# A change to a kernel

A Trainium2 kernel in Tile for eight cores. Each change is traced through the code before it is run; then its result is given, and at the end why.

## The inputs

From the reference program:

~~~python
D_MODEL = 1024
BATCH = 1
SEQ = 1024
DEPTH = 1
D_CONV = D_MODEL // 2
CONV_WIDTH = 31
M_INNER = D_MODEL // 2
M_HEADS = 4
M_HEAD_DIM = M_INNER // M_HEADS
QK_CONV_WIDTH = 4
CHUNK = 64
N_GROUPS = 4
E_PER_GROUP = 8
N_EXPERTS = N_GROUPS * E_PER_GROUP
TOP_K = 2
D_EXPERT = D_MODEL // 2
EXPERT_ROWS = 128
RMS_EPS = 1e-6
LN_EPS = 1e-5
IN_WIDTHS = (D_CONV, D_CONV, M_INNER, M_INNER, M_INNER, M_INNER, M_HEADS, M_HEADS, D_MODEL, D_MODEL)
D_IN = 2 * D_CONV + 4 * M_INNER + 2 * M_HEADS + 2 * D_MODEL
kernel_name = "hybrid_conformer_mlstm_hmoe_adaln"
_drawn_inputs = setup_float32
def setup_float32(seed: int = 0) -> dict:
    key = jax.random.key(0)
    ks = jax.random.split(key, 32)
    L, D = DEPTH, D_MODEL
    def nrm(k, shape, scale):
        return jax.random.normal(k, shape, jnp.float32) * scale
    b_if = jnp.concatenate([
        nrm(ks[6], (L, M_HEADS), 0.1),
        jnp.linspace(3.0, 6.0, M_HEADS, dtype=jnp.float32)[None, :] + nrm(ks[7], (L, M_HEADS), 0.1)], axis=-1)
    return {
        "x": nrm(ks[0], (BATCH, SEQ, D), 1.0),
        "c": nrm(ks[1], (BATCH, D), 1.0),
        "w_ada": nrm(ks[2], (L, D, 6 * D), 0.5 * D ** -0.5),
        "b_ada": nrm(ks[3], (L, 6 * D), 0.02),
        "g_norm1": 1.0 + nrm(ks[4], (L, D), 0.02),
        "w_in": nrm(ks[5], (L, D, D_IN), D ** -0.5),
        "b_if": b_if,
        "conv_dw_w": nrm(ks[8], (L, CONV_WIDTH, D_CONV), CONV_WIDTH ** -0.5),
        "conv_dw_b": nrm(ks[9], (L, D_CONV), 0.02),
        "conv_ln_g": 1.0 + nrm(ks[10], (L, D_CONV), 0.02),
        "conv_ln_b": nrm(ks[11], (L, D_CONV), 0.02),
        "w_conv_out": nrm(ks[12], (L, D_CONV, D), D_CONV ** -0.5),
        "qk_conv_w": nrm(ks[13], (L, QK_CONV_WIDTH, 2 * M_INNER), QK_CONV_WIDTH ** -0.5),
        "qk_conv_b": nrm(ks[14], (L, 2 * M_INNER), 0.02),
        "m_norm_g": 1.0 + nrm(ks[15], (L, M_INNER), 0.02),
        "w_m_out": nrm(ks[16], (L, M_INNER, D), M_INNER ** -0.5),
        "w_out": nrm(ks[17], (L, D, D), D ** -0.5),
        "g_norm2": 1.0 + nrm(ks[18], (L, D), 0.02),
        "w_rg": nrm(ks[19], (L, D, N_GROUPS), D ** -0.5),
        "b_rg": nrm(ks[20], (L, N_GROUPS), 0.01),
        "w_re": nrm(ks[21], (L, D, N_EXPERTS), D ** -0.5),
        "b_re": nrm(ks[22], (L, N_EXPERTS), 0.01),
        "w_e_gate": nrm(ks[23], (L, N_EXPERTS, D, D_EXPERT), D ** -0.5),
        "w_e_up": nrm(ks[24], (L, N_EXPERTS, D, D_EXPERT), D ** -0.5),
        "w_e_down": nrm(ks[25], (L, N_EXPERTS, D_EXPERT, D), D_EXPERT ** -0.5),
        "g_final": 1.0 + nrm(ks[26], (D,), 0.02),
    }
def setup_float32(seed=0):
    import zlib
    import numpy as np
    out = dict(_drawn_inputs(seed))
    spreads = {}
    factors = {'b_ada': 2.913,
     'g_norm1': 8.0,
     'conv_dw_b': 8.0,
     'conv_ln_g': 8.0,
     'conv_ln_b': 8.0,
     'qk_conv_b': 8.0,
     'm_norm_g': 8.0,
     'g_norm2': 5.55,
     'b_rg': 8.0,
     'b_re': 8.0,
     'g_final': 2.8}
    for name, (base, spread) in spreads.items():
        noise = np.random.default_rng([zlib.crc32(name.encode()), seed]).standard_normal(out[name].shape)
        drawn = base * np.exp(spread * noise) if base else spread * noise
        out[name] = __import__('jax').numpy.asarray(drawn.astype(out[name].dtype))
    for name, factor in factors.items():
        out[name] = (out[name] * factor).astype(out[name].dtype)
    return out
def setup_inputs():
    return {k: jnp.asarray(v).astype(jnp.bfloat16) for k, v in setup_float32(0).items()}
~~~

## The kernel

This version passes the check below. Parts that the changes do not touch are left out, as marked.

~~~python
import numpy as np
import concourse.bass as bass
from concourse import mybir
RG = [list(range(8))]
NEG = -1.0e30
NP = 2
def input_shard_spec():
    A = ("core_a", "core_b", "hbm")
    return {
        "w_ada": (None, None, A),
        "w_e_gate": (None, A, None, None),
        "w_e_up": (None, A, None, None),
        "w_e_down": (None, A, None, None),
    }
def _const_table():
    t = np.zeros((128, 384), np.float32)
    p = np.arange(128)
    t[:, 0:128] = np.eye(128)
    t[:, 128:256] = (p[:, None] <= p[None, :])
    t[:, 256:384] = (p[:, None] < p[None, :])
    return t
def _core_table():
# ... lines 23 to 38 left out
def kernel(tc, ins, outs):
    nc = tc.nc
    bf, f32, f16, fr = (mybir.dt.bfloat16, mybir.dt.float32, mybir.dt.float16, mybir.dt.float32r)
    i32, u32 = mybir.dt.int32, mybir.dt.uint32
    AF, OP, AX = mybir.ActivationFunctionType, mybir.AluOpType, mybir.AxisListType
    V, S, G, T = nc.vector, nc.scalar, nc.gpsimd, nc.tensor
    ds = bass.ds
    ctab = nc.inline_tensor(_const_table(), name="ctab")
    ptab = nc.inline_tensor(_core_table(), name="ptab")
    pid = nc.sync.partition_id()
    head = (pid >> 1).with_bounds(min_val=0, max_val=3)
    x, w_in = ins["x"], ins["w_in"]
    def bcast(ap, n):
        return ap.unsqueeze(len(ap.shape)).to_broadcast(list(ap.shape) + [n])
    def exch(o, i, pat, kind, **kw):
        with tc.collective(replica_groups=RG, shared_outs=[o], sems=1) as cc:
            (r,) = cc.sems
            inc = cc.remote_dma_broadcast_einops(o, i, remote_sem=r, **{kind: pat}, **kw)
            cc.wait_inc(r, inc, acquire=[o])
    with (
        tc.sbuf_pool(name="keep", bufs=1) as K,
        tc.psum_pool(name="ps", bufs=8) as PS,
        tc.tile_pool(name="dr", bufs=1, space=bass.MemoryType.DRAM) as DR,
    ):
        def ps(shape, dt, name):
            return PS.tile(shape, dt, name=name, tag="b")
        A = tc.sbuf_pool(name="pa", bufs=1)
        PA = A.__enter__()
        X_ = tc.sbuf_pool(name="px", bufs=1)
        PX = X_.__enter__()
        rows = PA.tile([128, 128], bf, name="rows")
        V.memset(rows[:], 0.0)
        def ld(dst, src, eng=None):
            return (eng or nc.sync).dma_start(out=dst, in_=src)
        r128 = lambda ap: ap.rearrange("(k p) -> k p", p=128)
        ld(rows[0:8, :], r128(ins["c"][0]))
        ct = K.tile([128, 384], f32, name="ct")
        ld(ct[:], ctab[:, :])
        wada = PX.tile([128, 8, 768], bf, name="wada")
# ... lines 78 to 90 left out
        pt = K.tile([128, 784], f32, name="pt")
        ld(pt[:], ptab[:, :, :][ds(pid, 1)].rearrange("o p f -> (o p) f"))
        dww = PA.tile([128, 64], bf, name="dww")
# ... lines 94 to 96 left out
        bif8 = PA.tile([128, 8], bf, name="bif8")
        ld(bif8[:], ins["b_if"][0:1, :].to_broadcast([128, 8]), nc.scalar)
        brt = PA.tile([128, 36], bf, name="brt")
        ld(brt[:, 0:4], ins["b_rg"][0:1, :].to_broadcast([128, 4]), nc.scalar)
        ld(brt[:, 4:36], ins["b_re"][0:1, :].to_broadcast([128, 32]), nc.scalar)
        xt = PX.tile([128, 8, 1024], bf, name="xt")
        for j in range(8):
            ld(xt[:, j, :], x[0][128 * j:128 * j + 128, :], nc.scalar if j % 2 else nc.sync)
        wr = PX.tile([128, 8, 840], bf, name="wr")
# ... lines 106 to 111 left out
        xo = K.tile([128, 1024], bf, name="xo")
        ld(xo[:], x[0][ds(pid * 128, 128), :])
        wrt_b = PA.tile([128, 8, 36], bf, name="wrt_b")
        ld(wrt_b[:, :, 0:4], ins["w_rg"][0].rearrange("(k p) c -> p k c", p=128))
        ld(wrt_b[:, :, 4:36], ins["w_re"][0].rearrange("(k p) c -> p k c", p=128))
        idf, tri, stri = ct[:, 0:128], ct[:, 128:256], ct[:, 256:384]
        idb = K.tile([128, 128], bf, name="idb")
        V.tensor_copy(idb[:], idf)
        ones_f = K.tile([128, 128], f32, name="ones_f")
        V.memset(ones_f[:], 1.0)
        nhf = K.tile([128, 8], f32, name="nhf")
        V.memset(nhf[:], -0.5)
        def rsq(out, ms, n=1):
            G.tensor_tensor(out, ms, nhf[:, 0:n], op=OP.pow)
        ones_r = K.tile([128, 128], fr, name="ones_r")
# ... lines 127 to 129 left out
        cols = K.tile([128, 128], f32, name="cols")
        V.tensor_copy(cols[:], pr[:])
        sc = PA.tile([128, 8], f32, name="sc")
        th = PA.tile([128, 8], f32, name="th")
# ... lines 134 to 136 left out
        cs = PA.tile([128, 8, 2], f16, name="cs")
        V.tensor_copy(cs[:, :, 0], sc[:])
        V.tensor_tensor(cs[:, :, 1], sc[:], cs[:, :, 0], op=OP.subtract)
        pm = ps([128, 6, 2], f32, "pm")
# ... lines 141 to 143 left out
        msend = K.tile([128, 6], f32, name="msend")
        mt = PA.tile([128, 6, 2], f32, name="mt")
        V.tensor_copy(mt[:], pm[:])
        V.tensor_tensor(msend[:], mt[:, :, 0], mt[:, :, 1], op=OP.add)
        mall = K.tile([128, 8, 6], f32, name="mall")
        exch(mall[:], msend[:], "R p f -> S p R f", "repeat")
        mod = K.tile([128, 48], f32, name="mod")
        V.tensor_tensor(mod[:], mall[:].rearrange("p r f -> p (r f)"), cols[:, 16:64], op=OP.add)
        bc = K.tile([128, 5, 8], f32, name="bc")
        a1 = K.tile([128, 8], f32, name="a1")
        V.scalar_tensor_tensor(a1[:], mod[:, 8:16], 1.0, cols[:, 8:16], op0=OP.add, op1=OP.mult)
        sh16 = K.tile([128, 8], f16, name="sh16")
# ... lines 156 to 161 left out
        ss = PA.tile([128, 8], f32, name="ss")
        junk = PX.tile([128, 1024], bf, name="junk")
        xT = PX.tile([128, 8, 1024], fr, name="xT")
# ... lines 165 to 170 left out
        ms = PA.tile([128, 8], f32, name="ms")
        V.tensor_scalar(ms[:], ss[:], 1.0 / 1024, 1e-6, op0=OP.mult, op1=OP.add)
        rstd = K.tile([128, 8], f32, name="rstd")
        rsq(rstd[:], ms[:], 8)
        std = PA.tile([128, 8], f32, name="std")
        V.tensor_tensor(std[:], ms[:], rstd[:], op=OP.mult)
        V.tensor_scalar(std[:], std[:], 1.0 / 128, None, op0=OP.mult)
        rbc = K.tile([128, 1024], f32, name="rbc")
        stdr = PX.tile([128, 1024], fr, name="stdr")
        for h in range(2):
            p1 = ps([128, 512], f32, "p1")
            p2 = ps([128, 512], f32, "p2")
            for j4 in range(4):
                j = 4 * h + j4
                dg = PA.tile([128, 128], f32, name="dg", bufs=2)
                V.tensor_scalar(dg[:], idf, rstd[:, j:j + 1], None, op0=OP.mult)
                T.matmul(p1[:, 128 * j4:128 * j4 + 128], ones_f[:], dg[:], start=True, stop=True)
                dr = PA.tile([128, 128], fr, name="dr", bufs=2)
# ... lines 189 to 192 left out
        wc = PX.tile([128, 8, 512], fr, name="wc")
        wt = PX.tile([128, 8, 452], fr, name="wt")
# ... lines 195 to 201 left out
        ifm = PA.tile([128, 8, 2, 4], f32, name="ifm")
        V.tensor_tensor(ifm[:], wr[:, :, 832:840].rearrange("p k (a b) -> p k a b", a=2),
                        pt[:, 4:12].rearrange("p (a b) -> p a b", a=2).unsqueeze(1).to_broadcast([128, 8, 2, 4]), op=OP.mult)
        ifs = PA.tile([128, 8, 2], f32, name="ifs")
        V.tensor_reduce(ifs[:], ifm[:], axis=AX.X, op=OP.add)
        ifb = PA.tile([128, 8, 2], bf, name="ifb")
# ... lines 208 to 211 left out
        shc = PX.tile([128, 512], fr, name="shc")
        sht = PX.tile([128, 452], fr, name="sht")
# ... lines 214 to 232 left out
        for g in range(2):
            raw = PA.tile([128, 1032], f16, name=f"raw{g}")
# ... lines 235 to 242 left out
        vt = K.tile([128, 8, 130], fr, name="vt")
        cst = K.tile([128, 2], f32, name="cst")
# ... lines 245 to 247 left out
        gsend = PA.tile([128, 8, 320], f16, name="gsend")
        ift = PA.tile([128, 8, 4], f32, name="ift")
        rhalf = PA.tile([128, 8], f32, name="rhalf")
# ... lines 251 to 259 left out
        grcv = K.tile([128, 8, 320], f16, name="grcv")
        exch(grcv[:], gsend[:], "R p S f -> S p R f", "rearrange")
        U = PA.tile([128, 1064], f16, name="U")
        V.memset(U[:, 0:33], 0.0)
        for h in range(2):
# ... lines 265 to 271 left out
            tb = PA.tile([128, 512], f32, name="tb", bufs=2)
            ta = PA.tile([128, 512], f32, name="ta", bufs=2)
# ... lines 274 to 279 left out
        Y_ = tc.sbuf_pool(name="py", bufs=1)
        PY = Y_.__enter__()
        pw = ps([128, 32], f32, "pw")
        dw2 = PY.tile([32, 128], bf, name="dw2")
        V.tensor_copy(dw2[:].rearrange("p (d c) -> p d c", d=2), dww[0:32, :].unsqueeze(1).to_broadcast([32, 2, 64]))
        T.matmul(pw[:], dw2[:], idb[0:32, 0:32], start=True, stop=True)
        wl = PY.tile([128, 32], f32, name="wl")
        V.tensor_scalar(wl[:], pw[:], 0.5, None, op0=OP.mult)
        wp = PY.tile([128, 16], f32, name="wp")
# ... lines 289 to 293 left out
        D = PY.tile([128, 16, 64], f16, name="D")
        G.tensor_tensor(D[0:64], idf[0:64, 0:64].unsqueeze(1).to_broadcast([64, 16, 64]), bcast(wp[0:64, :], 64), op=OP.mult)
        G.tensor_tensor(D[64:128], idf[64:128, 64:128].unsqueeze(1).to_broadcast([64, 16, 64]), bcast(wp[64:128, :], 64), op=OP.mult)
        onesb = PY.tile([128, 128], bf, name="onesb")
        V.memset(onesb[:], 1.0)
        bdw = PY.tile([128, 64], bf, name="bdw")
        V.memset(bdw[:], 0.0)
        ld(bdw[0:1, :], ins["conv_dw_b"][0].rearrange("(o c) -> o c", o=1)[:, ds(pid * 64, 64)])
        csend = PY.tile([128, 8, 64], f32, name="csend")
# ... lines 303 to 309 left out
        crcv = K.tile([128, 8, 64], f32, name="crcv")
        exch(crcv[:], csend[:], "R p S f -> S p R f", "rearrange")
        qT = K.tile([128, 512], f16, name="qT")
        kT = K.tile([128, 1024], f16, name="kT")
        for g in range(2):
            dq = PY.tile([128, 4, 128], f16, name="dq", bufs=2)
            G.tensor_tensor(dq[:], idf.unsqueeze(1).to_broadcast([128, 4, 128]), bcast(cols[:, 78 + 4 * g:82 + 4 * g], 128), op=OP.mult)
            for h in range(2):
# ... lines 318 to 322 left out
                else:
                    qs = PY.tile([128, 2, 2, 128], f32, name="qs", bufs=2)
                    S.activation(qs[:].rearrange("p a b c -> p (a b c)"), pq[:], AF.Silu, bias=cols[:, 76:77])
                    q0 = PY.tile([128, 2, 128], f32, name="q0", bufs=2)
# ... lines 327 to 329 left out
        bsel = PY.tile([128, 2, 4], f32, name="bsel")
        V.tensor_tensor(bsel[:], bif8[:].rearrange("p (a b) -> p a b", a=2), pt[:, 4:12].rearrange("p (a b) -> p a b", a=2), op=OP.mult)
        bia = PY.tile([128, 2], f32, name="bia")
        V.tensor_reduce(bia[:], bsel[:], axis=AX.X, op=OP.add)
        ig = PY.tile([128, 2, 8], f32, name="ig")
        V.tensor_tensor(ig[:].rearrange("p a j -> p j a"), ift[:, :, 0:2], ift[:, :, 2:4], op=OP.add)
        V.tensor_tensor(ig[:], ig[:], bcast(bia[:], 8), op=OP.add)
        ab = PY.tile([128, 8], f32, name="ab")
# ... lines 338 to 340 left out
        lf = PY.tile([128, 8], f32, name="lf")
# ... lines 342 to 345 left out
        Fs = PY.tile([8, 256], f32, name="Fs")
# ... lines 347 to 349 left out
        off = PY.tile([8, 1], f32, name="off")
        V.tensor_copy(off[:], po[:])
        F = PY.tile([8, 128], f32, name="F")
        V.tensor_scalar(F[:], Fs[:, 0:128], off[:], None, op0=OP.add)
        gr = PY.tile([8, 128], f32, name="gr")
        V.tensor_tensor(gr[:], Fs[:, 128:256], F[:], op=OP.subtract)
        cm = PY.tile([8, 128], f32, name="cm")
# ... lines 357 to 359 left out
        tm = PY.tile([8, 8], f32, name="tm")
        V.tensor_tensor(tm[:], ptm[:], tri[0:8, 0:8], op=OP.mult)
        tms = PY.tile([8, 8], f32, name="tms")
        sl = PY.tile([8, 8], f32, name="sl")
        V.tensor_scalar(sl[:], tri[0:8, 0:8], -1.0, 1.0, op0=OP.mult, op1=OP.add)
        V.tensor_tensor(tms[:], ptm[:], sl[:], op=OP.mult)
        pmx = PY.tile([8, 1], f32, name="pmx")
        V.tensor_reduce(pmx[:], tms[:], axis=AX.X, op=OP.max)
        nM = PY.tile([8, 128], f32, name="nM")
        V.tensor_scalar(nM[:], cm[:], pmx[:], -1.0, op0=OP.max, op1=OP.mult)
        nmt = PY.tile([8, 128], f32, name="nmt")
# ... lines 371 to 374 left out
        nmb = PY.tile([128, 512], f32, name="nmb")
# ... lines 376 to 379 left out
        gc = PY.tile([128, 12], f32, name="gc")
        V.tensor_copy(gc[:], pgc[:, 0:12])
        flo = PY.tile([128, 4], f32, name="flo")
        S.activation(flo[:], gc[:, 8:12], AF.Exp)
        dgA = PY.tile([128, 2, 512], f32, name="dgA")
# ... lines 385 to 387 left out
        P = PY.tile([128, 8, 512], fr, name="P")
        for s in range(8):
            i0 = s // 2
            n = 512 - 128 * i0
            pS = ps([128, 512], f32, "pS")
            T.matmul(pS[:, 0:n], kT[:, 128 * s:128 * s + 128], qT[:, 128 * i0:512], start=True, stop=True)
            E = PY.tile([128, 512], f32, name="E", bufs=3)
# ... lines 395 to 397 left out
            V.tensor_tensor(P[:, s, 0:n], pS[:, 0:n], E[:, 0:n], op=OP.mult)
        hs_ = PY.tile([128, 8, 128], f32, name="hs_")
        pav = [ps([128, 2, 130], f32, "pav") for _ in range(2)]
        for i in range(4):
            for s in range(2 * i + 2):
                o = 128 * (i - s // 2)
                T.matmul(pav[i // 2][:, i % 2, :], P[:, s, o:o + 128], vt[:, s, :], start=s == 0, stop=s == 2 * i + 1)
        den = PY.tile([128, 4], f32, name="den")
# ... lines 406 to 410 left out
        dpar = PY.tile([128, 2, 4], f32, name="dpar")
# ... lines 412 to 416 left out
        hrcv = K.tile([128, 8, 128], f32, name="hrcv")
        exch(hrcv[:], hs_[:], "R p S f -> S p R f", "rearrange")
        wrt = K.tile([128, 8, 36], f32, name="wrt")
        G.tensor_copy(wrt[:], wrt_b[:])
        brf = K.tile([128, 36], f32, name="brf")
# ... lines 422 to 424 left out
        B_ = tc.sbuf_pool(name="pb", bufs=1)
        PB = B_.__enter__()
        wfr = {}
        for nm, kt in (("w_conv_out", 4), ("w_m_out", 4), ("w_out", 8)):
            t = PB.tile([128, kt, 1024], fr, name="fr_" + nm)
            wfr[nm] = t
            src = ins[nm][0].rearrange("(k p) c -> p k c", p=128)
            for k in range(0, kt, 2):
                st = PB.tile([128, 2, 1024], bf, name="stg", bufs=2)
                ld(st[:], src[:, k:k + 2, :])
                G.tensor_copy(t[:, k:k + 2, :], st[:])
        rowt = PB.tile([128, 5, 1024], f32, name="rowt")
        for m in range(5):
            for h in range(2):
                pb = ps([128, 512], f32, "pb")
# ... lines 440 to 442 left out
                (S.copy if h else V.tensor_copy)(rowt[:, m, 512 * h:512 * h + 512], pb[:])
        def layer_stats(src, n, out, name):
            st = PB.tile([128, 6], f32, name="bn" + name, bufs=2)
            V.bn_stats(st[:], src)
            V.bn_aggr(out, st[:])
        mv = PB.tile([128, 2], f32, name="mv")
        layer_stats(crcv[:].rearrange("p r c -> p (r c)"), 512, mv[:], "c")
        rs = PB.tile([128, 1], f32, name="rs")
        V.tensor_scalar(rs[:], mv[:, 1:2], 1e-5, None, op0=OP.add)
        rsq(rs[:], rs[:])
        un = PB.tile([128, 512], f32, name="un")
        V.tensor_scalar(un[:], crcv[:].rearrange("p r c -> p (r c)"), mv[:, 0:1], rs[:], op0=OP.subtract, op1=OP.mult)
        pu = ps([128, 4, 128], f32, "pu")
        uT = PB.tile([128, 4, 128], fr, name="uT")
# ... lines 457 to 460 left out
        hm = PB.tile([128, 4, 128], f32, name="hm")
        hv = hrcv[:].rearrange("p (h a) c -> p h a c", a=2)
        V.tensor_tensor(hm[:], hv[:, :, 0, :], hv[:, :, 1, :], op=OP.add)
        mh = PB.tile([128, 4, 2], f32, name="mh")
        for h in range(4):
            layer_stats(hm[:, h, :], 128, mh[:, h, :], "h")
        rh = PB.tile([128, 4], f32, name="rh")
# ... lines 468 to 471 left out
        ho = PB.tile([128, 512], f32, name="ho")
# ... lines 473 to 475 left out
        hT = PB.tile([128, 4, 128], fr, name="hT")
        for k in range(4):
            T.transpose(ph[:, k, :], ho[:, 128 * k:128 * k + 128], idf)
        mg5 = PB.tile([128, 4], f32, name="mg5")
        V.tensor_scalar(mg5[:], cols[:, 72:76], 0.5, None, op0=OP.mult)
        V.tensor_tensor(hT[:], ph[:], bcast(mg5[:], 128), op=OP.mult)
        mg = PB.tile([128, 1024], f32, name="mg")
        for h in range(2):
# ... lines 484 to 487 left out
            t1 = PB.tile([128, 512], f32, name="t1", bufs=2)
# ... lines 489 to 493 left out
            t2 = PB.tile([128, 512], f32, name="t2", bufs=2)
# ... lines 495 to 497 left out
        mT = PB.tile([128, 8, 128], fr, name="mT")
# ... lines 499 to 503 left out
        x1 = K.tile([128, 1024], f32, name="x1")
        for h in range(2):
            hs = slice(512 * h, 512 * h + 512)
            py = ps([128, 512], f32, "py")
# ... lines 508 to 511 left out
        s2 = PB.tile([128, 1], f32, name="s2")
        jk = PB.tile([128, 1024], bf, name="jk")
# ... lines 514 to 516 left out
        h2 = PB.tile([128, 1024], f32, name="h2")
        V.scalar_tensor_tensor(h2[:], x1[:], s2[:], rowt[:, 1, :], op0=OP.mult, op1=OP.mult)
        V.tensor_tensor(h2[:], h2[:], rowt[:, 2, :], op=OP.add)
        h2b = PB.tile([128, 1024], bf, name="h2b")
        V.tensor_copy(h2b[:], h2[:])
        h2all = DR.tile([1024, 1024], bf, name="h2all")
        exch(h2all[:], h2b[:], "R p f -> S (R p) f", "repeat")
        h2T = PB.tile([128, 8, 128], f32, name="h2T")
# ... lines 525 to 532 left out
        lg = PB.tile([128, 36], f32, name="lg")
        V.tensor_tensor(lg[:], pl[:], brf[:], op=OP.add)
        gm = PB.tile([128, 1], f32, name="gm")
        V.tensor_reduce(gm[:], lg[:, 0:4], axis=AX.X, op=OP.max)
        oh = PB.tile([128, 4], f32, name="oh")
        V.tensor_scalar(oh[:], lg[:, 0:4], gm[:], None, op0=OP.is_equal)
        tg = PB.tile([128, 4], f32, name="tg")
        V.tensor_scalar(tg[:], lg[:, 0:4], gm[:], None, op0=OP.subtract)
        S.activation(tg[:], tg[:], AF.Tanh, scale=0.5)
        tq = PB.tile([128, 4], f32, name="tq")
# ... lines 543 to 545 left out
        pg = PB.tile([128, 1], f32, name="pg")
        V.tensor_reduce(pg[:], tg[:], axis=AX.X, op=OP.add)
        V.reciprocal(pg[:], pg[:])
        pen = PB.tile([128, 4], f32, name="pen")
        V.tensor_scalar(pen[:], oh[:], -1.0, -NEG, op0=OP.add, op1=OP.mult)
        lm = PB.tile([128, 4, 8], f32, name="lm")
# ... lines 552 to 554 left out
        m8 = PB.tile([128, 8], f32, name="m8")
        V.max(m8[:], lmf)
        dd = PB.tile([128, 2], f32, name="dd")
# ... lines 558 to 562 left out
        e1 = PB.tile([128, 32], f32, name="e1")
        e2 = PB.tile([128, 32], f32, name="e2")
        V.tensor_scalar(e1[:], lmf, m8[:, 0:1], dd[:, 0:1], op0=OP.is_equal, op1=OP.mult)
        V.tensor_scalar(e2[:], lmf, m8[:, 1:2], dd[:, 1:2], op0=OP.is_equal, op1=OP.mult)
        rsend = PB.tile([128, 8, 4], f32, name="rsend")
        V.tensor_tensor(rsend[:].rearrange("p s e -> p (s e)"), e1[:], e2[:], op=OP.add)
        rw = K.tile([128, 8, 4], f32, name="rw")
        exch(rw[:], rsend[:], "R p S f -> S p R f", "rearrange")
        gtb = K.tile([128, 2, 1024], f32, name="gtb")
        G.tensor_copy(gtb[:], rowt[:, 3:5, :])
        B_.__exit__(None, None, None)
        C_ = tc.sbuf_pool(name="pc", bufs=1)
        PC = C_.__enter__()
        iot = PC.tile([128, 1024], f32, name="iot")
        G.iota(iot[:], pattern=[[1, 1024]], base=0, channel_multiplier=0, allow_small_or_imprecise_dtypes=True)
        tokv = PC.tile([128, 8, 2], f32, name="tokv")
        G.iota(tokv[:, :, 0], pattern=[[1, 8]], base=0, channel_multiplier=0, allow_small_or_imprecise_dtypes=True)
        G.iota(tokv[:, :, 1], pattern=[[0, 8]], base=0, channel_multiplier=1, allow_small_or_imprecise_dtypes=True)
        ind = PC.tile([128, 8, 4], f32, name="ind")
        V.tensor_scalar(ind[:], rw[:], 0.0, None, op0=OP.is_gt)
        ce = PC.tile([128, 8, 4], f32, name="ce")
        V.memset(ce[:, 0, :], 0.0)
        for j in range(1, 8):
            V.tensor_tensor(ce[:, j, :], ce[:, j - 1, :], ind[:, j - 1, :], op=OP.add)
        prk = ps([128, 32], f32, "prk")
        T.matmul(prk[:], stri, ind[:].rearrange("p j e -> p (j e)"), start=True, stop=False)
        T.matmul(prk[:], ones_f[:], ce[:].rearrange("p j e -> p (j e)"), start=False, stop=True)
        rk = PC.tile([128, 32], f32, name="rk")
        V.scalar_tensor_tensor(rk[:], prk[:], 1.0, ind[:].rearrange("p j e -> p (j e)"), op0=OP.add, op1=OP.mult)
        V.tensor_scalar(rk[:], rk[:], -1.0, None, op0=OP.add)
        tw = PC.tile([128, 8, 4, 4], bf, name="tw")
        V.tensor_copy(tw[:, :, :, 0:2], tokv[:].unsqueeze(2).to_broadcast([128, 8, 4, 2]))
        V.tensor_copy(tw[:, :, :, 2], rw[:])
        V.tensor_tensor(tw[:, :, :, 3], rw[:], tw[:, :, :, 2], op=OP.subtract)
        NE = 4 * NP
        wts = []
        for e in range(4):
            wg = PC.tile([128, 8, 512], bf, name="wg", bufs=2)
            ld(wg[:], ins["w_e_gate"][0, e].rearrange("(k p) f -> p k f", p=128))
            wu = PC.tile([128, 8, 512], bf, name="wu", bufs=2)
            ld(wu[:], ins["w_e_up"][0, e].rearrange("(k p) f -> p k f", p=128))
            wd = PC.tile([128, 4, 1024], bf, name="wd", bufs=2)
            ld(wd[:], ins["w_e_down"][0, e].rearrange("(k p) f -> p k f", p=128))
            wts.append((wg, wu, wd))
        ys = PC.tile([128, NE, 1024], bf, name="ys")
        sct = PC.tile([128, NE, 1024], bf, name="sct")
        for e in range(4):
            wg, wu, wd = wts[e]
            for b in range(NP):
                q = e * NP + b
                oh_ = PC.tile([128, 8, 128], bf, name="oh_", bufs=2)
                for j in range(8):
                    V.tensor_scalar(oh_[:, j, :], iot[:, 128 * b:128 * b + 128], rk[:, 4 * j + e:4 * j + e + 1], None, op0=OP.is_equal)
                pid_ = ps([128, 4], f32, "pid_")
                for j in range(8):
                    T.matmul(pid_[:], oh_[:, j, :], tw[:, j, e, :], start=j == 0, stop=j == 7)
                sl4 = PC.tile([128, 4], f32, name="sl4", bufs=2)
                V.tensor_copy(sl4[:], pid_[:])
                idx = PC.tile([128, 2], f32, name="idx", bufs=2)
                V.scalar_tensor_tensor(idx[:, 0:1], sl4[:, 0:1], 128.0, sl4[:, 1:2], op0=OP.mult, op1=OP.add)
                V.tensor_tensor(idx[:, 1:2], sl4[:, 2:3], sl4[:, 3:4], op=OP.add)
                iu = PC.tile([128, 1], u32, name="iu", bufs=2)
                V.tensor_copy(iu[:], idx[:, 0:1])
                V.tensor_scalar(sct[:, q, :], iot[:], idx[:, 0:1], None, op0=OP.is_equal)
                xg = PC.tile([128, 1024], bf, name="xg", bufs=2)
                G.indirect_dma_start(out=xg[:], out_offset=None, in_=h2all[:], in_offset=bass.IndirectOffsetOnAxis(ap=iu[:, 0:1], axis=0))
                pxg = ps([128, 8, 128], bf, "pxg")
                for k in range(8):
                    T.transpose(pxg[:, k, :], xg[:, 128 * k:128 * k + 128], idb[:])
                xgT = PC.tile([128, 8, 128], bf, name="xgT", bufs=2)
                V.tensor_copy(xgT[:], pxg[:])
                pg_ = ps([128, 4, 128], f32, "pg_")
                pu_ = ps([128, 4, 128], f32, "pu_")
                for (w, p_) in ((wg, pg_), (wu, pu_)):
                    for f in range(4):
                        for k in range(8):
                            T.matmul(p_[:, f, :], w[:, k, 128 * f:128 * f + 128], xgT[:, k, :], start=k == 0, stop=k == 7)
                sg = PC.tile([128, 4, 128], f32, name="sg", bufs=2)
                S.activation(sg[:], pg_[:], AF.Silu)
                hb = PC.tile([128, 4, 128], bf, name="hb", bufs=2)
                V.tensor_tensor(hb[:], sg[:], pu_[:], op=OP.mult)
                for h in range(2):
                    pd = ps([128, 512], f32, "pd")
                    for f in range(4):
                        T.matmul(pd[:], hb[:, f, :], wd[:, f, 512 * h:512 * h + 512], start=f == 0, stop=f == 3)
                    S.activation(ys[:, q, 512 * h:512 * h + 512], pd[:], AF.Copy, scale=idx[:, 1:2])
        ysend = PC.tile([128, 8, 1024], bf, name="ysend")
        for j in range(8):
            for h in range(2):
                pcm = ps([128, 512], f32, "pcm")
                for q in range(NE):
                    T.matmul(pcm[:], sct[:, q, 128 * j:128 * j + 128], ys[:, q, 512 * h:512 * h + 512], start=q == 0, stop=q == NE - 1)
                (S.copy if h else V.tensor_copy)(ysend[:, j, 512 * h:512 * h + 512], pcm[:])
        yr = PC.tile([128, 8, 1024], bf, name="yr")
        exch(yr[:], ysend[:], "R p S f -> S p R f", "rearrange")
        x2 = PC.tile([128, 1024], f32, name="x2")
# ... lines 659 to 665 left out
        s3 = PC.tile([128, 1], f32, name="s3")
        jk2 = PC.tile([128, 1024], bf, name="jk2")
# ... lines 668 to 670 left out
        ob = PC.tile([128, 1024], bf, name="ob")
        V.scalar_tensor_tensor(ob[:], x2[:], s3[:], gtb[:, 1, :], op0=OP.mult, op1=OP.mult)
        oall = PC.tile([128, 8, 1024], bf, name="oall")
        exch(oall[:], ob[:], "R p f -> S p R f", "repeat")
        ld(outs[0][0].rearrange("(r p) d -> p r d", p=128), oall[:])
        C_.__exit__(None, None, None)
~~~

## The check

Each version is built for the chip and then run in the instruction-level simulator with its race detector on. The run must end, and the outputs must be finite and agree with the reference within bounds. A version can fail by a data race, a semaphore race, a deadlock, NaN or inf, wrong values, a read of memory that it has not written, or a refusal by the build. The simulator fills memory that was never written with NaN and refuses most reads of bytes that still belong to an earlier tile. Tile gives a tile its slot at its first write; tiles of one tag take their slots in the order in which the code first writes them, while other ready work may be reordered; a deadlock over slots is found when the kernel is built.

## Change 1, to the kernel above

~~~diff
--- before.py
+++ after.py
@@ -3,14 +3,11 @@
 from concourse import mybir
 RG = [list(range(8))]
 NEG = -1.0e30
-NP = 2
+CAP = 256
 def input_shard_spec():
     A = ("core_a", "core_b", "hbm")
     return {
         "w_ada": (None, None, A),
-        "w_e_gate": (None, A, None, None),
-        "w_e_up": (None, A, None, None),
-        "w_e_down": (None, A, None, None),
     }
 def _const_table():
     t = np.zeros((128, 384), np.float32)
@@ -277,8 +274,34 @@
             V.scalar_tensor_tensor(U[0:64, 32 + 512 * h:544 + 512 * h], tb[0:64, :], 1.0, ta[0:64, :], op0=OP.add, op1=OP.mult)
             V.scalar_tensor_tensor(U[64:128, 33 + 512 * h:545 + 512 * h], tb[64:128, :], 1.0, ta[64:128, :], op0=OP.add, op1=OP.mult)
         X_.__exit__(None, None, None)
+        W_ = tc.sbuf_pool(name="pw", bufs=1, side="right")
+        PW = W_.__enter__()
+        F_ = tc.sbuf_pool(name="pf", bufs=1, side="right")
+        PF = F_.__enter__()
         Y_ = tc.sbuf_pool(name="py", bufs=1)
         PY = Y_.__enter__()
+        wfr = {}
+        for nm, kt in (("w_conv_out", 4), ("w_m_out", 4), ("w_out", 8)):
+            t = PF.tile([128, kt, 1024], fr, name="fr_" + nm)
+            wfr[nm] = t
+            src = ins[nm][0].rearrange("(k p) c -> p k c", p=128)
+            for k in range(kt):
+                st = PY.tile([128, 1024], bf, name="stg", bufs=3)
+                ld(st[:], src[:, k, :])
+                G.tensor_copy(t[:, k, :], st[:])
+        wts = []
+        def load_expert(pool, e):
+            out = []
+            for nm, key, kt, n in (("wg", "w_e_gate", 8, 512), ("wu", "w_e_up", 8, 512), ("wd", "w_e_down", 4, 1024)):
+                t = pool.tile([128, kt, n], bf, name=f"{nm}{e}")
+                src = ins[key][0][ds(pid + 8 * e, 1)].rearrange("o (k p) f -> p (o k) f", p=128)
+                for h in range(2):
+                    sl = slice(h * kt // 2, (h + 1) * kt // 2)
+                    ld(t[:, sl, :], src[:, sl, :])
+                out.append(t)
+            wts.append(out)
+        for e in range(1):
+            load_expert(PW, e)
         pw = ps([128, 32], f32, "pw")
         dw2 = PY.tile([32, 128], bf, name="dw2")
         V.tensor_copy(dw2[:].rearrange("p (d c) -> p d c", d=2), dww[0:32, :].unsqueeze(1).to_broadcast([32, 2, 64]))
@@ -309,6 +332,11 @@
         S.copy(csend[:], pcv[:])
         crcv = K.tile([128, 8, 64], f32, name="crcv")
         exch(crcv[:], csend[:], "R p S f -> S p R f", "rearrange")
+        ybuf = DR.tile([1024, 1024], bf, name="ybuf")
+        zt = PY.tile([128, 1024], bf, name="zt")
+        G.memset(zt[:], 0.0)
+        for j in range(8):
+            ld(ybuf[128 * j:128 * j + 128, :], zt[:])
         qT = K.tile([128, 512], f16, name="qT")
         kT = K.tile([128, 1024], f16, name="kT")
         for g in range(2):
@@ -385,23 +413,23 @@
         for a in range(2):
             V.tensor_tensor(dgA[:, a, :].rearrange("p (i t) -> p i t", i=4), nmb[:].rearrange("p (i t) -> p i t", i=4),
                             pt[:, 12 + 128 * a:140 + 128 * a].unsqueeze(1).to_broadcast([128, 4, 128]), op=OP.add)
-        P = PY.tile([128, 8, 512], fr, name="P")
+        P = [PY.tile([128, 512 - 128 * (q // 2)], fr, name=f"P{q}") for q in range(8)]
         for s in range(8):
             i0 = s // 2
             n = 512 - 128 * i0
             pS = ps([128, 512], f32, "pS")
             T.matmul(pS[:, 0:n], kT[:, 128 * s:128 * s + 128], qT[:, 128 * i0:512], start=True, stop=True)
-            E = PY.tile([128, 512], f32, name="E", bufs=3)
+            E = PY.tile([128, 512], f32, name="E", bufs=2)
             S.activation(E[:, 0:128], dgA[:, s % 2, 128 * i0:128 * i0 + 128], AF.Exp, bias=gc[:, s:s + 1])
             if n > 128:
                 S.activation(E[:, 128:n], nmb[:, 128 * i0 + 128:512], AF.Exp, bias=gc[:, s:s + 1])
-            V.tensor_tensor(P[:, s, 0:n], pS[:, 0:n], E[:, 0:n], op=OP.mult)
+            V.tensor_tensor(P[s][:], pS[:, 0:n], E[:, 0:n], op=OP.mult)
         hs_ = PY.tile([128, 8, 128], f32, name="hs_")
         pav = [ps([128, 2, 130], f32, "pav") for _ in range(2)]
         for i in range(4):
             for s in range(2 * i + 2):
                 o = 128 * (i - s // 2)
-                T.matmul(pav[i // 2][:, i % 2, :], P[:, s, o:o + 128], vt[:, s, :], start=s == 0, stop=s == 2 * i + 1)
+                T.matmul(pav[i // 2][:, i % 2, :], P[s][:, o:o + 128], vt[:, s, :], start=s == 0, stop=s == 2 * i + 1)
         den = PY.tile([128, 4], f32, name="den")
         for a in range(2):
             V.tensor_copy(den[:, 2 * a:2 * a + 2], pav[a][:, :, 128])
@@ -424,23 +452,15 @@
         A.__exit__(None, None, None)
         B_ = tc.sbuf_pool(name="pb", bufs=1)
         PB = B_.__enter__()
-        wfr = {}
-        for nm, kt in (("w_conv_out", 4), ("w_m_out", 4), ("w_out", 8)):
-            t = PB.tile([128, kt, 1024], fr, name="fr_" + nm)
-            wfr[nm] = t
-            src = ins[nm][0].rearrange("(k p) c -> p k c", p=128)
-            for k in range(0, kt, 2):
-                st = PB.tile([128, 2, 1024], bf, name="stg", bufs=2)
-                ld(st[:], src[:, k:k + 2, :])
-                G.tensor_copy(t[:, k:k + 2, :], st[:])
-        rowt = PB.tile([128, 5, 1024], f32, name="rowt")
+        rowt = PB.tile([128, 3, 1024], f32, name="rowt")
+        gtb = K.tile([128, 2, 1024], f32, name="gtb")
         for m in range(5):
             for h in range(2):
                 pb = ps([128, 512], f32, "pb")
                 for k4 in range(4):
                     k = 4 * h + k4
                     T.matmul(pb[:, 128 * k4:128 * k4 + 128], bc[:, m, k:k + 1].to_broadcast([128, 128]), idf, start=True, stop=True)
-                (S.copy if h else V.tensor_copy)(rowt[:, m, 512 * h:512 * h + 512], pb[:])
+                (S.copy if h else V.tensor_copy)((rowt[:, m] if m < 3 else gtb[:, m - 3])[:, 512 * h:512 * h + 512], pb[:])
         def layer_stats(src, n, out, name):
             st = PB.tile([128, 6], f32, name="bn" + name, bufs=2)
             V.bn_stats(st[:], src)
@@ -565,96 +585,140 @@
         V.tensor_scalar(e1[:], lmf, m8[:, 0:1], dd[:, 0:1], op0=OP.is_equal, op1=OP.mult)
         V.tensor_scalar(e2[:], lmf, m8[:, 1:2], dd[:, 1:2], op0=OP.is_equal, op1=OP.mult)
         rsend = PB.tile([128, 8, 4], f32, name="rsend")
-        V.tensor_tensor(rsend[:].rearrange("p s e -> p (s e)"), e1[:], e2[:], op=OP.add)
+        V.tensor_tensor(rsend[:].rearrange("p s e -> p e s"), e1[:].rearrange("p (e s) -> p e s", e=4), e2[:].rearrange("p (e s) -> p e s", e=4), op=OP.add)
         rw = K.tile([128, 8, 4], f32, name="rw")
         exch(rw[:], rsend[:], "R p S f -> S p R f", "rearrange")
-        gtb = K.tile([128, 2, 1024], f32, name="gtb")
-        G.tensor_copy(gtb[:], rowt[:, 3:5, :])
         B_.__exit__(None, None, None)
-        C_ = tc.sbuf_pool(name="pc", bufs=1)
+        F_.__exit__(None, None, None)
+        C_ = tc.sbuf_pool(name="pc", bufs=1, side="right")
         PC = C_.__enter__()
-        iot = PC.tile([128, 1024], f32, name="iot")
+        for e in range(1, 4):
+            load_expert(PC, e)
+        M_ = tc.sbuf_pool(name="pm", bufs=1)
+        PC = M_.__enter__()
+        iot = PC.tile([128, 1024], f16, name="iot")
         G.iota(iot[:], pattern=[[1, 1024]], base=0, channel_multiplier=0, allow_small_or_imprecise_dtypes=True)
-        tokv = PC.tile([128, 8, 2], f32, name="tokv")
-        G.iota(tokv[:, :, 0], pattern=[[1, 8]], base=0, channel_multiplier=0, allow_small_or_imprecise_dtypes=True)
-        G.iota(tokv[:, :, 1], pattern=[[0, 8]], base=0, channel_multiplier=1, allow_small_or_imprecise_dtypes=True)
-        ind = PC.tile([128, 8, 4], f32, name="ind")
+        ce = PC.tile([128, 4], f32, name="ce")
+        G.iota(ce[:], pattern=[[CAP, 4]], base=1, channel_multiplier=0, allow_small_or_imprecise_dtypes=True)
+        ones_b = PC.tile([128, 128], bf, name="ones_b")
+        V.memset(ones_b[:], 1.0)
+        stri_b = PC.tile([128, 128], bf, name="stri_b")
+        V.tensor_copy(stri_b[:], stri)
+        tw = PC.tile([128, 8, 5], bf, name="tw")
+        G.iota(tw[:, :, 0], pattern=[[1, 8]], base=0, channel_multiplier=0, allow_small_or_imprecise_dtypes=True)
+        G.iota(tw[:, :, 1], pattern=[[0, 8]], base=0, channel_multiplier=1, allow_small_or_imprecise_dtypes=True)
+        G.memset(tw[:, :, 4], 1.0)
+        ind = PC.tile([128, 8, 4], bf, name="ind")
         V.tensor_scalar(ind[:], rw[:], 0.0, None, op0=OP.is_gt)
-        ce = PC.tile([128, 8, 4], f32, name="ce")
-        V.memset(ce[:, 0, :], 0.0)
-        for j in range(1, 8):
-            V.tensor_tensor(ce[:, j, :], ce[:, j - 1, :], ind[:, j - 1, :], op=OP.add)
-        prk = ps([128, 32], f32, "prk")
-        T.matmul(prk[:], stri, ind[:].rearrange("p j e -> p (j e)"), start=True, stop=False)
-        T.matmul(prk[:], ones_f[:], ce[:].rearrange("p j e -> p (j e)"), start=False, stop=True)
-        rk = PC.tile([128, 32], f32, name="rk")
-        V.scalar_tensor_tensor(rk[:], prk[:], 1.0, ind[:].rearrange("p j e -> p (j e)"), op0=OP.add, op1=OP.mult)
-        V.tensor_scalar(rk[:], rk[:], -1.0, None, op0=OP.add)
-        tw = PC.tile([128, 8, 4, 4], bf, name="tw")
-        V.tensor_copy(tw[:, :, :, 0:2], tokv[:].unsqueeze(2).to_broadcast([128, 8, 4, 2]))
-        V.tensor_copy(tw[:, :, :, 2], rw[:])
-        V.tensor_tensor(tw[:, :, :, 3], rw[:], tw[:, :, :, 2], op=OP.subtract)
-        NE = 4 * NP
-        wts = []
-        for e in range(4):
-            wg = PC.tile([128, 8, 512], bf, name="wg", bufs=2)
-            ld(wg[:], ins["w_e_gate"][0, e].rearrange("(k p) f -> p k f", p=128))
-            wu = PC.tile([128, 8, 512], bf, name="wu", bufs=2)
-            ld(wu[:], ins["w_e_up"][0, e].rearrange("(k p) f -> p k f", p=128))
-            wd = PC.tile([128, 4, 1024], bf, name="wd", bufs=2)
-            ld(wd[:], ins["w_e_down"][0, e].rearrange("(k p) f -> p k f", p=128))
-            wts.append((wg, wu, wd))
-        ys = PC.tile([128, NE, 1024], bf, name="ys")
-        sct = PC.tile([128, NE, 1024], bf, name="sct")
-        for e in range(4):
-            wg, wu, wd = wts[e]
-            for b in range(NP):
-                q = e * NP + b
-                oh_ = PC.tile([128, 8, 128], bf, name="oh_", bufs=2)
-                for j in range(8):
-                    V.tensor_scalar(oh_[:, j, :], iot[:, 128 * b:128 * b + 128], rk[:, 4 * j + e:4 * j + e + 1], None, op0=OP.is_equal)
-                pid_ = ps([128, 4], f32, "pid_")
-                for j in range(8):
-                    T.matmul(pid_[:], oh_[:, j, :], tw[:, j, e, :], start=j == 0, stop=j == 7)
-                sl4 = PC.tile([128, 4], f32, name="sl4", bufs=2)
-                V.tensor_copy(sl4[:], pid_[:])
-                idx = PC.tile([128, 2], f32, name="idx", bufs=2)
-                V.scalar_tensor_tensor(idx[:, 0:1], sl4[:, 0:1], 128.0, sl4[:, 1:2], op0=OP.mult, op1=OP.add)
-                V.tensor_tensor(idx[:, 1:2], sl4[:, 2:3], sl4[:, 3:4], op=OP.add)
-                iu = PC.tile([128, 1], u32, name="iu", bufs=2)
-                V.tensor_copy(iu[:], idx[:, 0:1])
-                V.tensor_scalar(sct[:, q, :], iot[:], idx[:, 0:1], None, op0=OP.is_equal)
-                xg = PC.tile([128, 1024], bf, name="xg", bufs=2)
-                G.indirect_dma_start(out=xg[:], out_offset=None, in_=h2all[:], in_offset=bass.IndirectOffsetOnAxis(ap=iu[:, 0:1], axis=0))
-                pxg = ps([128, 8, 128], bf, "pxg")
-                for k in range(8):
-                    T.transpose(pxg[:, k, :], xg[:, 128 * k:128 * k + 128], idb[:])
-                xgT = PC.tile([128, 8, 128], bf, name="xgT", bufs=2)
-                V.tensor_copy(xgT[:], pxg[:])
-                pg_ = ps([128, 4, 128], f32, "pg_")
-                pu_ = ps([128, 4, 128], f32, "pu_")
-                for (w, p_) in ((wg, pg_), (wu, pu_)):
-                    for f in range(4):
-                        for k in range(8):
-                            T.matmul(p_[:, f, :], w[:, k, 128 * f:128 * f + 128], xgT[:, k, :], start=k == 0, stop=k == 7)
-                sg = PC.tile([128, 4, 128], f32, name="sg", bufs=2)
-                S.activation(sg[:], pg_[:], AF.Silu)
-                hb = PC.tile([128, 4, 128], bf, name="hb", bufs=2)
-                V.tensor_tensor(hb[:], sg[:], pu_[:], op=OP.mult)
-                for h in range(2):
-                    pd = ps([128, 512], f32, "pd")
-                    for f in range(4):
-                        T.matmul(pd[:], hb[:, f, :], wd[:, f, 512 * h:512 * h + 512], start=f == 0, stop=f == 3)
-                    S.activation(ys[:, q, 512 * h:512 * h + 512], pd[:], AF.Copy, scale=idx[:, 1:2])
-        ysend = PC.tile([128, 8, 1024], bf, name="ysend")
+        prk = ps([128, 9, 4], f32, "prk")
+        T.matmul(prk[:, 0:8, :], stri_b[:], ind[:], start=True, stop=False)
+        for j in range(7):
+            T.matmul(prk[:, j + 1:8, :], ones_b[:], ind[:, j, :].unsqueeze(1).to_broadcast([128, 7 - j, 4]), start=False, stop=j == 6)
         for j in range(8):
-            for h in range(2):
-                pcm = ps([128, 512], f32, "pcm")
-                for q in range(NE):
-                    T.matmul(pcm[:], sct[:, q, 128 * j:128 * j + 128], ys[:, q, 512 * h:512 * h + 512], start=q == 0, stop=q == NE - 1)
-                (S.copy if h else V.tensor_copy)(ysend[:, j, 512 * h:512 * h + 512], pcm[:])
+            T.matmul(prk[:, 8, :], ones_b[:], ind[:, j, :], start=j == 0, stop=j == 7)
+        rks = PC.tile([128, 9, 4], f32, name="rks")
+        V.tensor_copy(rks[:], prk[:])
+        wtok = PC.tile([128, 8], f32, name="wtok")
+        V.tensor_reduce(wtok[:], rw[:], axis=AX.X, op=OP.add)
+        V.tensor_copy(tw[:, :, 2], wtok[:])
+        V.tensor_tensor(tw[:, :, 3], wtok[:], tw[:, :, 2], op=OP.subtract)
+        cn = PC.tile([1, 9], f32, name="cn")
+        V.tensor_scalar(cn[:, 0:4], rks[0:1, 8, :], 128.0, float(CAP), op0=OP.max, op1=OP.min)
+        V.tensor_scalar(cn[:, 4:8], rks[0:1, 8, :], 128.0, 510.0, op0=OP.is_gt, op1=OP.mult)
+        V.tensor_scalar(cn[:, 4:8], cn[:, 4:8], 2.0, None, op0=OP.add)
+        V.tensor_reduce(cn[:, 8:9], rks[0:1, 8, :], axis=AX.X, op=OP.max)
+        cni = PC.tile([1, 9], i32, name="cni")
+        V.tensor_copy(cni[:], cn[:])
+        R0 = [T.shape_register(e) for e in range(4)]
+        R1 = [T.shape_register(4 + e) for e in range(4)]
+        PEe = [mybir.EngineType.PE]
+        def moe_pass(first):
+            t0 = PC.tile([128, 8, 4], f32, name="t0")
+            slot = PC.tile([128, 8], f32, name="slot")
+            t1_ = PC.tile([128, 8, 4], f32, name="t1_")
+            V.tensor_scalar(t0[:], rks[:, 0:8, :], float(CAP), None, op0=OP.is_lt)
+            if not first:
+                V.tensor_scalar(t1_[:], rks[:, 0:8, :], 0.0, None, op0=OP.is_ge)
+                V.tensor_tensor(t0[:], t0[:], t1_[:], op=OP.mult)
+            V.tensor_tensor(t0[:], t0[:], ind[:], op=OP.mult)
+            V.tensor_tensor(t1_[:], rks[:, 0:8, :], ce[:].unsqueeze(1).to_broadcast([128, 8, 4]), op=OP.add)
+            V.tensor_tensor(t0[:], t0[:], t1_[:], op=OP.mult)
+            V.tensor_reduce(slot[:], t0[:], axis=AX.X, op=OP.add)
+            V.tensor_scalar(slot[:], slot[:], -1.0, None, op0=OP.add)
+            oh = PC.tile([128, 8, 4 * CAP], bf, name="oh")
+            for j in range(8):
+                V.tensor_scalar(oh[:, j, :], iot[:], slot[:, j:j + 1], None, op0=OP.is_equal)
+            iug = PC.tile([128, 2, 4], u32, name="iug")
+            ius = PC.tile([128, 2, 4], u32, name="ius")
+            wsl = PC.tile([128, 2, 4], f32, name="wsl")
+            for b in range(2):
+                pid_ = ps([128, 4, 5], f32, "pid_")
+                for e in range(4):
+                    q = 2 * e + b
+                    for j in range(8):
+                        T.matmul(pid_[:, e, :], oh[:, j, 128 * q:128 * q + 128], tw[:, j, :], start=j == 0, stop=j == 7)
+                sl = PC.tile([128, 4, 5], f32, name="sl", bufs=2)
+                V.tensor_copy(sl[:], pid_[:])
+                ix = PC.tile([128, 4], f32, name="ix", bufs=2)
+                V.scalar_tensor_tensor(ix[:], sl[:, :, 0], 128.0, sl[:, :, 1], op0=OP.mult, op1=OP.add)
+                V.tensor_copy(iug[:, b, :], ix[:])
+                V.tensor_tensor(wsl[:, b, :], sl[:, :, 2], sl[:, :, 3], op=OP.add)
+                V.tensor_scalar(ix[:], ix[:], 2048.0, None, op0=OP.add)
+                V.scalar_tensor_tensor(ix[:], sl[:, :, 4], -2048.0, ix[:], op0=OP.mult, op1=OP.add)
+                V.tensor_copy(ius[:, b, :], ix[:])
+            if first:
+                for e in range(4):
+                    n0 = nc.values_load(cni[0:1, e:e + 1], engines=PEe, min_val=128, max_val=CAP)
+                    n1 = nc.values_load(cni[0:1, 4 + e:5 + e], engines=PEe, min_val=2, max_val=512)
+                    T.move_shape([R0[e], R1[e]], [[(1, n0)], [(1, n1)]])
+            for e in range(4):
+                wg, wu, wd = wts[e]
+                xgT = PC.tile([128, 8, CAP], bf, name="xgT", bufs=2)
+                for b in range(2):
+                    xg = PC.tile([128, 1024], bf, name="xg", bufs=3)
+                    G.indirect_dma_start(out=xg[:], out_offset=None, in_=h2all[:], in_offset=bass.IndirectOffsetOnAxis(ap=iug[:, b, e:e + 1], axis=0))
+                    pxg = ps([128, 8, 128], bf, "pxg")
+                    for k in range(8):
+                        T.transpose(pxg[:, k, :], xg[:, 128 * k:128 * k + 128], idb[:])
+                    (S.copy if b else V.tensor_copy)(xgT[:, :, 128 * b:128 * b + 128], pxg[:])
+                def dyn(ap, r):
+                    return ap.shape_from_register(r) if first else ap
+                hb = PC.tile([128, 4, CAP], bf, name="hb", bufs=2)
+                for f2 in range(2):
+                    pg_ = ps([128, 2, CAP], f32, "pg_")
+                    pu_ = ps([128, 2, CAP], f32, "pu_")
+                    for (w, p_) in ((wg, pg_), (wu, pu_)):
+                        for f in range(2):
+                            fo = 128 * (2 * f2 + f)
+                            for k in range(8):
+                                T.matmul(dyn(p_[:, f, :], R0[e]), w[:, k, fo:fo + 128], dyn(xgT[:, k, :], R0[e]), start=k == 0, stop=k == 7)
+                    sg = PC.tile([128, 2, CAP], f32, name="sg", bufs=2)
+                    S.activation(sg[:], pg_[:], AF.Silu)
+                    V.tensor_tensor(hb[:, 2 * f2:2 * f2 + 2, :], sg[:], pu_[:], op=OP.mult)
+                for b in range(2):
+                    ys = PC.tile([128, 1024], bf, name="ys", bufs=3)
+                    for h in range(2):
+                        pd = ps([128, 512], f32, "pd")
+                        d = (lambda ap: dyn(ap, R1[e])) if b else (lambda ap: ap)
+                        for f in range(4):
+                            T.matmul(d(pd[:]), hb[:, f, 128 * b:128 * b + 128], d(wd[:, f, 512 * h:512 * h + 512]), start=f == 0, stop=f == 3)
+                        if h:
+                            S.activation(ys[:, 512:1024], pd[:], AF.Copy, scale=wsl[:, b, e:e + 1])
+                        else:
+                            V.tensor_scalar(ys[:, 0:512], pd[:], wsl[:, b, e:e + 1], None, op0=OP.mult)
+                    i = G.indirect_dma_start(out=ybuf[:], out_offset=bass.IndirectOffsetOnAxis(ap=ius[:, b, e:e + 1], axis=0),
+                                             in_=ys[:], in_offset=None, bounds_check=1023, oob_is_err=False)
+        moe_pass(True)
+        npass = nc.values_load(cni[0:1, 8:9], min_val=0, max_val=1024)
+        with tc.If(npass > CAP):
+            with tc.For_i(CAP, npass, CAP):
+                V.tensor_scalar(rks[:, 0:8, :], rks[:, 0:8, :], -float(CAP), None, op0=OP.add)
+                moe_pass(False)
+        M_.__exit__(None, None, None)
+        D_ = tc.sbuf_pool(name="pd", bufs=1)
+        PC = D_.__enter__()
         yr = PC.tile([128, 8, 1024], bf, name="yr")
-        exch(yr[:], ysend[:], "R p S f -> S p R f", "rearrange")
+        exch(yr[:], ybuf[:].rearrange("(s p) f -> p s f", p=128), "R p S f -> S p R f", "rearrange")
         x2 = PC.tile([128, 1024], f32, name="x2")
         for h in range(2):
             hs = slice(512 * h, 512 * h + 512)
@@ -673,4 +737,6 @@
         oall = PC.tile([128, 8, 1024], bf, name="oall")
         exch(oall[:], ob[:], "R p f -> S p R f", "repeat")
         ld(outs[0][0].rearrange("(r p) d -> p r d", p=128), oall[:])
+        D_.__exit__(None, None, None)
         C_.__exit__(None, None, None)
+        W_.__exit__(None, None, None)
~~~

### Trace

1. Hunks in order.
 - `NP` becomes `CAP = 256`; the three expert shard entries leave `input_shard_spec`.
 - After `X_.__exit__`: right-side pools `pw` and `pf`. The `fr_` weights move to PF, `stg` becomes [128,1024] with 3 buffers, and `load_expert` brings expert 0 into PW.
 - New DRAM tile `ybuf`, zeroed from `zt`.
 - `P` becomes eight triangular tiles; `E` goes from 3 buffers to 2.
 - PB: `wfr` is gone, `rowt` shrinks to 3 rows, and `gtb` (K) takes rows 3 and 4 straight from PSUM.
 - `rsend` changes its expert order.
 - The MoE is rewritten: experts 1..3 in the right pool, pool `pm`, rank matmuls in bank tile `prk`, shape registers R0/R1, `moe_pass`, scatter into `ybuf`, and a conditional loop over extra passes.
 - Tail: pool `pd`; `exch` reads `ybuf`.

2. Routing. Does the new order match the weights loaded? `e1` is indexed 8e+s. `rearrange("p (e s) -> p e s", e=4)` written into `rsend` viewed as p e s gives `rsend[p,s,e]` = weight of expert 8e+s. Core s receives local e, and `ds(pid + 8 * e, 1)` loads expert pid+8e. They match. With unsharded inputs, index 31 is the maximum (pid 7, e 3), in range.

3. `wtok` sums a token's four local weights, and `slot` sums four masked ranks. That is right only if a token has at most one expert per core. `oh` and `pen` (which uses `-NEG`) restrict the choice to one group, so the top two differ in s and sit on different cores. For each core only one e is nonzero, barring exact ties. This closes.

4. Ranks. `prk[:, 0:8, :]` gets the strict lower count within block j with `start=True`. Trip j=0 adds block 0's count to blocks 1..7, j=3 to 4..7, and j=6 to block 7 with `stop`. The next group, `prk[:, 8, :]`, has `start=j == 0`. Does that clear spoil the first group? The Trainium skill's PSUM page says that `first_mm` clears bits, not data, over the bank and quadrants. The first group is finished by then and matmuls complete in program order, so columns 0..31 keep their sums. Row 8 holds totals. All matmuls have bf16 operands and an fp32 output of 36 columns.

5. Slots. `ce` is 1+256e. For an included token the sum is rank+1+256e, minus 1; excluded gives -1. Thus the range is 0..1023 against `iot`, whose f16 values are exact to 1023. In `tw`, 0..7 and 0..127 are exact in bf16; column 4 is one; columns 2 and 3 are high part and residue.

6. Indices. An occupied slot gives `ix` = token, then `ius` = token+2048-2048 = token. An empty slot gives `iug` = 0 (a legal gather) and `ius` = 2048, above `bounds_check=1023`, so it is dropped. A token appears in at most one slot, so scatter indices do not repeat. The DRAM tile dependencies order the zero fill, the scatters and the `exch`. No race is visible.

7. Space. PF takes 16*4096 = 64 KiB and PW 24 KiB. In the PY phase K, PA and PY are also live, each partly left out (K's printed tiles near 45 KiB, PA and PY several tens together). A total cannot be formed from printed lines. The cuts to `E` and `P` free 2 KiB and 6 KiB. In the MoE phase, weights take 96 KiB, `oh` 16 KiB, the pairs and triples of work tiles about 28 KiB, plus K: comfortably under 208 KiB. `rowt` and `gtb` together are the former five rows; every `gtb` half is written by V or S before the tail reads it.

8. Register values. `cn[:, 0:4]` = min(max(count,128),256). `cn[:, 4:8]` = 512 if count>128, else 2. R0 therefore holds 128..256 and R1 holds 2 or 512, inside the stated bounds. `move_shape` precedes all uses on the same engine.

9. First pass, expert e, f2=0. `pg_` is [128,2,256] fp32, exactly one bank. Writes: `T.matmul(dyn(p_[:, f, :], R0[e]), ... dyn(xgT[:, k, :], R0[e]), ...)`. With `first` true, `dyn` shortens the output to R0 columns. For count 64, R0 = 128: f=0 writes columns 0..127 and f=1 writes 256..383 of the bank. Columns 128..255 and 384..511 are not written by this tile.

10. Who else writes those columns before the read? Nothing: no memset of `pg_` or `pu_` is printed, and `start=True` clears bits only. The read is `S.activation(sg[:], pg_[:], AF.Silu)`, the whole [128,2,256]; `V.tensor_tensor(..., sg[:], pu_[:])` likewise reads all 512 columns. Neither read passes through `dyn`. Tag "b" rotates eight banks, so the uncovered columns hold bytes of an earlier tile such as `pb` or `pxg`.

11. Could counts make every R0 equal 256? 1024 tokens with two experts each are 2048 assignments over 32 experts, a mean of 64. All experts at 256 or above would need 8192. So most experts necessarily have R0 below 256, and the short write happens for any input.

12. Same shape in the down product. For b=1 with count ≤128, `d(pd[:])` writes 2 columns of 512; then `V.tensor_scalar(ys[:, 0:512], pd[:], ...)` and `S.activation(ys[:, 512:1024], pd[:], ...)` read all 512. 510 columns are stale per half.

13. Would the values matter? Slots 128..255 of such an expert are empty, so `ius` is 2048 and the scatter drops those rows. Stale finite numbers would therefore never reach `ybuf`. The arithmetic is harmless by design, but the check refuses most reads of bytes still belonging to an earlier tile, whatever is later done with them. The remaining doubt is whether a register-shaped write is accounted as covering the full static access pattern; the Trainium skill does not say.

14. Remaining places. The overflow loop uses `dyn` as identity (full writes), and passes 2 onward subtract 256 and mask ranks below 0, so indexing is right. `PC` inside `moe_pass` resolves to pool `pm` when it is called. `exch` of `ybuf` viewed as p s f matches the former `ysend` layout.

15. Weighing. Routing, ranks, scatter indices and PSUM grouping hold. The fault met on every schedule is the full-width read of `pg_`/`pu_` after a write of only R0 columns, followed by the same in `pd`. The forecast is a refused read of stale PSUM bytes at the first short expert. The residual chances are that dynamic writes count as full, giving a pass, or that the tight PY phase does not fit.

Verdict before the run: it reads memory that it has not written, or goes out of bounds (chance of passing: 33 in 100).

### Result

The version read memory that it had not written, or went out of bounds.

~~~text
concourse.bass_interp.WorkerFailure: Worker process crashed during simulation: 1 (exit code 1), 2 (exit code 1), 3 (exit code 1), 4 (exit code 1), 5 (exit code 1), 6 (exit code 1), 7 (exit code 1), 8 (exit code 1)
Worker 1 raised RuntimeError: Attempt to read data for psum tensor pg__1741 (id: 83) accessed memory that's potentially conflicting with
- pmT_1374 (line 61, id: 75)
(The other workers' errors are in this exception's `raised`, and on stderr.)
~~~

## Trying a fix

Steps 9 and 10 found this: `pg__1741` (id 83) is read at full width by the Silu while R0 shortened its matmuls, so bytes of `pmT_1374` (id 75, line 61) remain. Step 12 names the same slip in `pd`. Zeroing `pg_`, `pu_` and `pd` beforehand gives every read column an owner.

~~~diff
--- before.py
+++ after.py
@@ -688,4 +688,7 @@
                     pg_ = ps([128, 2, CAP], f32, "pg_")
                     pu_ = ps([128, 2, CAP], f32, "pu_")
+                    if first:
+                        V.memset(pg_[:], 0.0)
+                        V.memset(pu_[:], 0.0)
                     for (w, p_) in ((wg, pg_), (wu, pu_)):
                         for f in range(2):
@@ -701,4 +704,6 @@
                         pd = ps([128, 512], f32, "pd")
                         d = (lambda ap: dyn(ap, R1[e])) if b else (lambda ap: ap)
+                        if first and b:
+                            V.memset(pd[:], 0.0)
                         for f in range(4):
                             T.matmul(d(pd[:]), hb[:, f, 128 * b:128 * b + 128], d(wd[:, f, 512 * h:512 * h + 512]), start=f == 0, stop=f == 3)
~~~

Each shortened matmul now overwrites the front of a bank that VectorE has zeroed; `start` clears bits and leaves the other columns at zero, so the full reads see finite owned data. No tile is added; the tiles now zeroed first may take their banks sooner among the eight. The main risk is a second fault so far unreached: the register-shaped `pd` product, the bounded scatter into `ybuf`, or its exchange. The trace found these sound. Chance of passing: 77 in 100.

The patched version passed the check.

The run confirms that zeroed banks close the refused reads; no chip ran it. The patch cures the fault: every column read is truly written. It costs 24 memsets, for each of which a bank's first matmul waits, needed or not. Forecast corrections: for f=1 `p_[:, f, :]` starts at column 256, not a bank's "front"; and step 12 faulted the register-shaped `pd` product, so not all "these" were "found sound". The code shows no other place.

## Why change 1 failed

The rule comes from the checker: a read may not take PSUM bytes that still belong to an earlier tile, and a register-shaped write takes over just the register's columns. Before the change all these matmuls were full width.

A chip run would probably not be harmed (not run): each output row depends only on its own `hb` column, and rows of empty slots get `ius` 2048, so they are dropped.

The trace in hindsight. Steps 9 and 10 decided it. One slip without effect is found: step 4 gives all the rank matmuls an output of 36 columns, which is the width of the tile `prk`; the widest of them writes 32. The counts hold: PF 64 KiB, PW 24 KiB, `P` 6 KiB smaller, 510 stale columns per half of `pd`. Step 10 offered `pb` or `pxg` as examples of the earlier owner; the message names `pmT`, whose lines are left out. The result settles step 13's doubt: a register-shaped write is not counted as covering its full static access pattern. It also settles step 7's space doubt, since the version was built and reached simulation. The slip of step 12 was mended together with the first in the patched version, so no run showed it alone.

To carry over. When a change shortens matmul outputs with a shape register, compare the columns written at the smallest register value with the columns the PSUM readers take, and where the readers take more, find earlier writes to the same tile that cover the rest, or narrow the read.
